# SwiGLU feed-forwards around a Hyena and windowed-attention mixer, with layer norms

A Trainium2 kernel in raw Bass, and a series of changes to it. Each change is traced through the code, then its result is given.

Weights stream as units: the sync engine loads each into one of two `raw` slots, the scalar engine rounds it into one (for a down unit, two) of four `ring_hi` slots, and Pool subtracts to get the remainder in `ring_lo`; the vector engine does this for unit 1 only. The tensor engine multiplies each tile of a unit as three products of high and low parts and hands ring slots back through `ring_freed`. Two feed-forwards enclose a mixer of Hyena long convolutions and windowed attention, and each of the three stages ends in a residual sum and a layer norm whose mean and variance are gathered in `ps[6]` and `ps[7]`. Counting semaphores such as `raw_loaded`, `unit_hi`, `unit_lo`, `squared` and `spec_ready` carry all order between engines.

## The inputs

The reference program's inputs, by name, type and shape:

~~~text
x: float32 [1, 512, 1024]
ln1_g: float32 [1, 1024]
ln1_b: float32 [1, 1024]
ffn1_w1: float32 [1, 1024, 2816]
ffn1_w3: float32 [1, 1024, 2816]
ffn1_w2: float32 [1, 2816, 1024]
w_in: float32 [1, 1024, 5120]
b_gate: float32 [1, 2048]
na_rpb: float32 [1, 8, 15, 31]
hy_short_w: float32 [1, 3, 1536]
hy_short_b: float32 [1, 1536]
hy_filt_w1: float32 [1, 33, 64]
hy_filt_b1: float32 [1, 64]
hy_filt_w2: float32 [1, 64, 64]
hy_filt_b2: float32 [1, 64]
hy_filt_w3: float32 [1, 64, 2048]
hy_filt_b3: float32 [1, 2048]
hy_filt_freq: float32 [1, 64]
hy_bias: float32 [1, 2, 512]
w_pa: float32 [1, 512, 1024]
w_pb: float32 [1, 512, 1024]
w_out: float32 [1, 1024, 1024]
ln2_g: float32 [1, 1024]
ln2_b: float32 [1, 1024]
ffn2_w1: float32 [1, 1024, 2816]
ffn2_w3: float32 [1, 1024, 2816]
ffn2_w2: float32 [1, 2816, 1024]
ln3_g: float32 [1, 1024]
ln3_b: float32 [1, 1024]
~~~

## The kernel

This version passes the check below. Parts that the changes do not touch are left out, as marked.

~~~python
from contextlib import ExitStack
import numpy as np
import concourse.bass as bass
from concourse import mybir
F32 = mybir.dt.float32
F32R = mybir.dt.float32r
ALU = mybir.AluOpType
ACT = mybir.ActivationFunctionType
AX = mybir.AxisListType
P = 128
D_MODEL, SEQ, D_FF = 1024, 512, 2816
GRID_W, KW, KH = 64, 16, 8
ROWS = SEQ // GRID_W
HEADS, HEAD_DIM = 8, 64
HY_WIDTH, HY_ORDER, EMB, HID = 512, 2, 33, 64
DEPTH = 1
ALPHA = (2 * DEPTH) ** 0.25
LN_EPS = 1e-5
DT = D_MODEL // P
FT = D_FF // P
CT = HY_WIDTH // P
TT = SEQ // P
HALF = SEQ // 2
UP_W = DT * P
DOWN_K = FT // 2
DOWN_W = DOWN_K * P
SLOTS = 4
UP_UNITS, DOWN_UNITS = 2 * FT, 2 * DT
FFN_UNITS = UP_UNITS + DOWN_UNITS
FFN_SLOTS = UP_UNITS + 2 * DOWN_UNITS
U_HYENA, U_Q, U_K, U_V, U_MIX, U_OUT = 0, 3 * CT, 4 * CT, 5 * CT, 6 * CT, 6 * CT + 3 * DT
MIX_UNITS = U_OUT + DT
RESIDUAL_TILES = DT
C_LN = 0
C_GATE = C_LN + 6 * DT
C_SW = C_GATE + 2 * DT
C_SB = C_SW + 9 * CT
C_HB = C_SB + 3 * CT
N_PARAM = C_HB + HY_ORDER * CT
SEG = (KH - 1) * (2 * KW - 1) + 2 * KW
BLOCKS = GRID_W // KW
KEYS = 2 * P
MASKED = -1e30
MAGIC = 1.5 * 2 ** 23
TWO_PI_PARTS = (6.28125, 0.0019350051879882812, 3.019916050561733e-07)
class Steps:
    def __init__(self, eng, sem):
        self.eng, self.sem, self.n, self.turn, self.first = eng, sem, 0, None, 0
    def then(self, ins):
        ins.then_inc(self.sem, 1)
        self.n += 1
        self.eng.wait_ge(self.sem, self.n if self.turn is None else self.turn + self.n)
    def loop(self, i, per_turn):
        self.turn, self.first, self.per_turn = i * per_turn, self.n, per_turn
    def end(self, turns):
        assert self.n - self.first == self.per_turn, (self.n - self.first, self.per_turn)
        self.n = self.first + turns * self.per_turn
        self.turn = None
def build(nc, xT, params, up1, down1, mix_units, up2, down2, ident, dft, feat, filt1, filt2, filt_cols,
          filt3, decay, rpb_seg, na_mask, out):
    with ExitStack() as ctx:
        base = (nc.sbuf_base + 63) // 64 * 64
        KB = 1024
        def at(name, shape, dt, offset):
            return nc.alloc_sbuf_tensor_at(name, shape, dt, offset=base + offset)
        def sem(name):
            return ctx.enter_context(nc.semaphore(name))
# ... lines 68 to 82 left out
        R = fixed + 3712 + 576
# ... lines 84 to 141 left out
        ps = [ctx.enter_context(nc.psum_tensor(f"ps{n}", [P, SEQ], F32)) for n in range(8)]
        MEAN, VAR = ps[6], ps[7]
# ... lines 144 to 181 left out
        SHIFT_TILES = 4
        SHIFT_AFTER = (6, 5, 6)
        UNIT0 = {"ffn1": 0, "mix": FFN_UNITS, "ffn2": FFN_UNITS + MIX_UNITS}
        SLOT0 = {"ffn1": 0, "mix": FFN_SLOTS, "ffn2": FFN_SLOTS + MIX_UNITS}
        def pad_of(n):
            return u_pad1 if n >= 8 and n % 2 == 0 else u_pad
        AHEAD = 3
        def used(phase, slots):
            return SLOTS + SLOT0[phase] + slots
        block = ctx.enter_context(nc.Block())
        @block.sync
        def _(sp):
            for q in range(4):
                if q < 2:
                    sp.dma_start(raw[:, q, 0:UP_W], up1[q]).then_inc(raw_loaded[q], 16)
                sp.dma_start(y[:, 2 * q:2 * q + 2, :], xT[:, 2 * q:2 * q + 2, :]).then_inc(x_loaded[q], 16)
            sp.dma_start(par[:], params).then_inc(small_loaded, 16)
# ... lines 199 to 202 left out
            sp.dma_start(f_cols[:], filt_cols).then_inc(filt_loaded, 16)
            def units(src, width, n, first):
                with sp.Fori(0, n // 2) as i:
                    for s in range(2):
                        sp.wait_ge(unit_lo, i * 2 + (first + s - 1))
                        sp.dma_start(raw[:, s, 0:width], src[i * 2 + s]).then_inc(raw_loaded[s], 16)
            def ffn(up, down, u0):
                skip = 2 if u0 == 0 else 0
                units(up[skip:], UP_W, UP_UNITS - skip, u0 + skip)
                units(down, DOWN_W, DOWN_UNITS, u0 + UP_UNITS)
# ... lines 213 to 218 left out
            sp.dma_start(decay_sb[:], decay).then_inc(mixer_loaded, 16)
            units(mix_units[4:U_MIX], UP_W, U_MIX - 4, u0 + 4)
            sp.wait_ge(spec_made, 8)
            sp.dma_start(seg_sb[:], rpb_seg).then_inc(na_loaded, 16)
            sp.dma_start(mask_sb[:], na_mask).then_inc(na_loaded, 16)
            units(mix_units[U_MIX:], UP_W, MIX_UNITS - U_MIX, u0 + U_MIX)
            ffn(up2, down2, UNIT0["ffn2"])
            for d in range(DT):
# ... lines 227 to 230 left out
        def _(pool):
            pool.sem_inc(ring_freed, SLOTS)
            def split(slot, width, raw_slot, unit):
                hi = ring_hi[:, slot * UP_W:slot * UP_W + width]
                lo = ring_lo[:, slot * UP_W:slot * UP_W + width]
                pool.wait_ge(unit_hi, unit + 1)
                pool.tensor_tensor(lo, raw[:, raw_slot, 0:width], hi.bitcast(F32), ALU.subtract
                                   ).then_inc(unit_lo, 1)
            def square_adds(n):
                for d in range(1, DT - 1):
                    pool.wait_ge(squared, n * DT + d + 1)
                    other = squares[:, 0, :] if d == 1 else square_sum[:]
                    if d > 1:
                        pool.wait_ge(square_added, n * (DT - 2) + d - 1)
                    pool.tensor_tensor(square_sum[:], other, squares[:, d % 2, :], ALU.add
                                       ).then_inc(square_added, 1)
            def centre(n):
                pool.wait_ge(offset_ready, 2 * n + 1)
                pool.wait_ge(squared, (n + 1) * DT)
                for d in range(DT // 2, DT):
                    pool.tensor_tensor(y[:, d, :], y[:, d, :], mean_left[:], ALU.subtract).then_inc(centred, 1)
            def up_units(n, unit0, first=0):
                with pool.Fori(first, n // SLOTS) as i:
                    for s in range(SLOTS):
                        split(s, UP_W, s % 2, i * SLOTS + (unit0 + s))
            def down_units(unit0):
                with pool.Fori(0, DOWN_UNITS // 2) as i:
                    for s in range(2):
                        split(2 * s, DOWN_W, s, i * 2 + (unit0 + s))
            split(0, UP_W, 0, 0)
            pool.wait_ge(unit_lo, 2)
            split(2, UP_W, 0, 2)
            split(3, UP_W, 1, 3)
            up_units(UP_UNITS, 0, first=1)
            down_units(UP_UNITS)
            square_adds(0)
            u0 = UNIT0["mix"]
            mix_lo_done = [0]
            def mix_lo(n):
                while mix_lo_done[0] <= n:
                    m = mix_lo_done[0]
                    split(m % SLOTS, UP_W, m % 2, u0 + m)
                    mix_lo_done[0] += 1
            def energy_tile(n):
                t, sq = n % TT, tap_sq[n % 2]
                pool.wait_ge(taps_hi_ready, 2 * n + 2)
                if t == 0 and n:
                    pool.wait_ge(energy_mm, 1)
                for way in range(2):
                    if t == 0 and way == 0:
                        continue
                    first = sq[:, 0, :] if t == 0 else energy[:]
                    if not (n == 0 and way == 1):
                        pool.wait_ge(energy_ready, 2 * n + way - 1 - (n // TT))
                    pool.tensor_tensor(energy[:], first, sq[:, way, :], ALU.add).then_inc(energy_ready, 1)
            def sin_terms(o, kt):
                zs = spec_z[:, kt, 1]
                if kt == 0:
                    pool.wait_ge(spec_freed, 12 + 4 * o)
                if o or kt:
                    pool.wait_ge(spec_made, 2 * (2 * o + kt))
                pool.tensor_tensor(prod[1][:], zs, spec_k[o][:, kt, 1], ALU.mult).then_inc(sin_products, 1)
                pool.tensor_tensor(zs, zs, spec_k[o][:, kt, 0], ALU.mult).then_inc(sin_products, 1)
            mix_lo(1)
            centre(0)
            mix_lo(3)
            pool.wait_ge(mixer_loaded, 48)
            pool.wait_ge(dft_hi_ready, 1)
            pool.tensor_tensor(dft_lo[:], dft_raw[:], dft_hi[:].bitcast(F32), ALU.subtract).then_inc(dft_ready, 1)
            for n in range(2 * TT):
                mix_lo(AHEAD + (n if n <= TT else (n + TT) // 2))
                energy_tile(n)
            mix_lo(AHEAD + TT + 2)
            for o in range(HY_ORDER):
                sin_terms(o, 0)
                mix_lo((12, 17)[o])
                sin_terms(o, 1)
                mix_lo((15, 19)[o])
            mix_lo(U_MIX + 3)
            pool.wait_ge(na_loaded, 32)
            pool.wait_ge(gated, 2 * CT)
            for h in range(HEADS):
                if h >= 2:
                    pool.wait_ge(scored, 2 * (h - 1))
                pos = 0
                for c0, cols in ((8, 8), (8, 8), (16, 16), (0, 16), (16, 16), (0, 16), (16, 8), (16, 8)):
# ... lines 317 to 319 left out
                    there = lambda t: t.rearrange("p a k -> p (a k)")[:, pos:pos + w].rearrange(
                        "p (r c) -> p r c", r=ROWS)
                    last = pool.tensor_tensor(there(bias_sb[:, h % 2]), seg, there(mask_sb[:]), ALU.add)
                    pos += w
                last.then_inc(bias_ready, 1)
            up_units(MIX_UNITS - U_MIX - 4, u0 + U_MIX + 4)
            square_adds(1)
            for n in range(SLOTS):
                if n == 2:
                    centre(1)
                split(n, UP_W, n % 2, UNIT0["ffn2"] + n)
            up_units(UP_UNITS, UNIT0["ffn2"], first=1)
            down_units(UNIT0["ffn2"] + UP_UNITS)
            square_adds(2)
            centre(2)
        @block.tensor
        def _(pe):
            def mm3(out_ps, lhs_hi, lhs_lo, rhs_hi, rhs_lo, start, stop, **kw):
                pe.matmul(out_ps, lhs_hi, rhs_hi, start=start, stop=False, **kw)
                pe.matmul(out_ps, lhs_hi, rhs_lo, start=False, stop=False, **kw)
                return pe.matmul(out_ps, lhs_lo, rhs_hi, start=False, stop=stop, **kw)
            def tile_of(slot, k):
                a = slot * UP_W + k * P
                return ring_hi[:, a:a + P], ring_lo[:, a:a + P]
            def unit_times(slot, out_ps, mov_hi, mov_lo, tiles=DT, first=0, start=True, stop=True):
                for k in range(tiles):
                    w_hi, w_lo = tile_of(slot, k + first)
                    last = mm3(out_ps, w_hi, w_lo, mov_hi(k), mov_lo(k), start and k == 0,
                               stop and k == tiles - 1)
                return last
            x_tile = (lambda k: x_hi[:, k, :], lambda k: x_lo[:, k, :])
            def first_pair(unit0, x_count):
                for k0 in range(0, DT, 2):
                    for s in range(2):
                        if k0 == 0:
                            pe.wait_ge(unit_lo, unit0 + s + 1)
                        for k in (k0, k0 + 1):
                            if s == 0:
# ... lines 358 to 362 left out
            def ffn_up(f, unit0, x_count):
                def turn(i, parts_of_turn):
                    for s in parts_of_turn:
                        if s % 2 == 0:
                            pe.wait_ge(up_freed, i * 2 + (f * FT + s // 2 + 1))
                        pe.wait_ge(unit_lo, i * SLOTS + (unit0 + s + 1))
                        unit_times(s, ps[s][:], *x_tile).then_inc(ring_freed, 1)
                pe.wait_ge(up_freed, f * FT + 1)
# ... lines 371 to 374 left out
            def ffn_down(f, r0, unit0):
                def out_tile(p, i=0):
                    pe.wait_ge(res_freed, i * 2 + (r0 + p + 1))
                    for half in range(2):
                        pe.wait_ge(unit_lo, i * 4 + (unit0 + 2 * p + half + 1))
                        for k in range(DOWN_K):
                            j = half * DOWN_K + k
                            if j == FT - 1:
                                pe.wait_ge(h_ready, (f + 1) * FT)
                            w_hi, w_lo = tile_of(2 * half, k)
                            last = mm3(ps[4 + p % 2][:], w_hi, w_lo, h_hi[:, j, :], h_lo[:, j, :],
                                       j == 0, j == FT - 1)
                        last.then_inc(ring_freed, 2)
                pe.wait_ge(h_ready, (f + 1) * FT - 1)
                with pe.Fori(0, DT // 2 - 1) as i:
                    for p in range(2):
                        out_tile(p, i)
                shift_sum(2 * f)
                if f == 0:
                    pe.wait_ge(hid_ready, 1)
                    pe.matmul(ps[7][0:HID, :], w_f2[:], hid1[:], start=True, stop=True).then_inc(hid_mm, 1)
                out_tile(DT - 2)
                out_tile(DT - 1)
            def shift_sum(n):
                pe.wait_ge(y_summed, n + 1)
                pe.matmul(MEAN[:], mean_of[:], y_sum[:], start=True, stop=True).then_inc(shift_mm, 1)
            def layer_norm(n):
                pe.wait_ge(c_summed, n + 1)
                pe.matmul(MEAN[:], mean_of[:], y_sum[:], start=True, stop=False)
                pe.wait_ge(square_added, (n + 1) * (DT - 2))
                pe.matmul(VAR[:], mean_of[:], square_sum[:], start=True, stop=False)
                pe.wait_ge(res_freed, 2 + (n + 1) * DT)
                pe.matmul(MEAN[:], mean_of[:], y[:, DT - 1, :], start=False, stop=True).then_inc(mean_ready, 1)
                pe.wait_ge(squared, (n + 1) * DT)
                pe.matmul(VAR[:], mean_of[:], squares[:, 1, :], start=False, stop=True).then_inc(var_ready, 1)
            pe.wait_ge(mean_set, 3)
            ffn_up(0, 0, 0)
            pe.wait_ge(filt_loaded, 64)
            pe.matmul(ps[7][0:HID, :], w_f1[:], feat_sb[:], start=True, stop=True).then_inc(hid_mm, 1)
            ffn_down(0, 0, UP_UNITS)
            layer_norm(0)
            u0 = UNIT0["mix"]
            def project(n):
                pe.wait_ge(proj_freed, n + 1)
                pe.wait_ge(unit_lo, u0 + n + 1)
                unit_times(n % SLOTS, ps[n % 2][:], *x_tile).then_inc(ring_freed, 1)
            def filter_tile(n):
                o, t = n // TT, n % TT
                if n >= 2:
                    pe.wait_ge(taps_made, n - 1)
                if n == TT:
                    pe.wait_ge(spec_freed, 4)
                tokens = hid[:, t * P:(t + 1) * P]
                for way in range(2):
                    col = (way * HY_ORDER + o) * HY_WIDTH
                    last = pe.matmul(ps[2 + 2 * (n % 2) + way][:], tokens, w_f3[:, col:col + HY_WIDTH],
                                     start=True, stop=True)
                last.then_inc(filt_mm, 1)
            def spectrum(v0, src, kinds):
# ... lines 434 to 444 left out
            taps = lambda rs, t: (taps_hi[:, rs, t, :], taps_lo[:, rs, t, :])
            z_of = lambda rs, t: (zy_hi[:, t, :], zy_lo[:, t, :])
            def energy_sum(o):
                pe.wait_ge(energy_ready, (2 * TT - 1) * (o + 1))
                for c in range(CT):
                    last = pe.matmul(ps[7][:, o * CT + c:o * CT + c + 1], energy[:, c * P:(c + 1) * P], mean_of[:, 0:1],
                                     start=True, stop=True)
                last.then_inc(energy_mm, 1)
# ... lines 453 to 462 left out
            def inverse(o, kt):
                for rs in range(2):
                    pe.wait_ge(spec_ready, 4 * o + 2 * kt + rs + 1)
                    for c in range(CT):
                        cols = slice(c * P, (c + 1) * P)
# ... lines 468 to 480 left out
            pe.wait_ge(ones_row, 1)
            pe.wait_ge(hid_ready, 2)
            pe.wait_ge(w_f3_ready, 1)
            filter_tile(0)
# ... lines 485 to 503 left out
            FILL = (((7, 8, 9), (10,), (11,)), ((12, 13, 14), (15,), (16, 17, 18, 19)))
# ... lines 505 to 577 left out
            with pe.Fori(0, 2) as i:
                for d in range(4):
                    b0 = 4 - 4 * (d % 2)
                    pe.wait_ge(m_made, i * 4 + (d + 1))
                    for m in range(3):
                        n = 3 * d + m
                        pe.wait_ge(unit_lo, i * 12 + (u0 + U_MIX + n + 1))
                        if m < 2:
                            last = unit_times(n % SLOTS, ps[b0 + m][:], *x_tile)
# ... lines 587 to 592 left out
            for d in range(DT):
                if d == 0:
                    pe.wait_ge(m_made, 2 + DT - 1)
                pe.wait_ge(res_freed, RESIDUAL_TILES + d + 1)
                pe.wait_ge(unit_lo, u0 + U_OUT + d + 1)
                for k in range(DT):
                    if d == 0:
# ... lines 600 to 610 left out
        def _(act):
            def split_x(pairs):
                for q in pairs:
                    act.wait_ge(x_loaded[q], 16)
                    for d in (2 * q, 2 * q + 1):
                        act.activation(x_hi[:, d, :], y[:, d, :], ACT.Copy).then_inc(x_hi_ready, 1)
            def unit_hi_of(width, slot, raw_slot, nth_load, slots_taken):
                act.wait_ge(raw_loaded[raw_slot], nth_load * 16)
                act.wait_ge(ring_freed, slots_taken)
                act.activation(ring_hi[:, slot * UP_W:slot * UP_W + width], raw[:, raw_slot, 0:width],
                               ACT.Copy).then_inc(unit_hi, 1)
            def up_hi(phase, n, i=0):
                unit_hi_of(UP_W, n % SLOTS, n % 2, i * 2 + (UNIT0[phase] // 2 + n // 2 + 1),
                           i * 4 + (SLOT0[phase] + n + 1))
            def down_hi(phase, n, i=0):
                unit_hi_of(DOWN_W, 2 * (n % 2), n % 2, i + ((UNIT0[phase] + UP_UNITS) // 2 + n // 2 + 1),
                           i * 4 + (SLOT0[phase] + UP_UNITS + 2 * (n + 1)))
            mix_hi_done = [0]
            def mix_hi(n):
                while mix_hi_done[0] <= min(n, MIX_UNITS - 1):
                    up_hi("mix", mix_hi_done[0])
                    mix_hi_done[0] += 1
            def ffn_up(f):
                phase = ("ffn1", "ffn2")[f]
                def tile(j, p, i):
                    act.wait_ge(ring_freed, i * 4 + used(phase, 2 * j + 2))
                    act.activation(act_gate[p], ps[2 * p][:], ACT.Silu).then_inc(gate_ready, 1)
                    act.wait_ge(up_freed, i * 2 + (2 + f * FT + j + 1))
                    act.activation(h_hi[:, i * 2 + j, :], h_prod[p], ACT.Copy).then_inc(h_hi_ready, 1)
                with act.Fori(0, FT // 2 - 1) as i:
                    for p in range(2):
                        up_hi(phase, 2 * p + AHEAD, i)
                        up_hi(phase, 2 * p + AHEAD + 1, i)
                        tile(p, p, i)
                up_hi(phase, UP_UNITS - 1)
                tile(FT - 2, 0, 0)
                down_hi(phase, 0)
                tile(FT - 1, 1, 0)
                down_hi(phase, 1)
                if f == 0:
                    act.wait_ge(arg_ready, 1)
                    act.activation(hid1[:], arg[:], ACT.Sin).then_inc(hid_ready, 1)
                with act.Fori(0, DOWN_UNITS // 2 - 1) as i:
                    for s in range(2):
                        down_hi(phase, 2 + s, i)
            def layer_norm(n, last):
                for d in range(DT):
                    if d < SHIFT_AFTER[n]:
                        act.wait_ge(shifted, sum(SHIFT_AFTER[:n]) + d + 1)
                    else:
                        act.wait_ge(res_freed, 2 + n * DT + d + 1)
                    if d >= 2:
                        act.wait_ge(square_added, n * (DT - 2) + max(d - 2, 1))
                    act.activation(squares[:, d % 2, :], y[:, d, :], ACT.Square).then_inc(squared, 1)
                    if n == 0 and d == SHIFT_AFTER[n] - 1:
                        act.wait_ge(arg_ready, 2)
                        act.activation(hid[0:HID, :], arg[:], ACT.Sin).then_inc(hid_ready, 1)
                    if d == DT - 2:
                        act.activation(one[:], mean_of[:, 0:1], ACT.Sqrt)
                        if n == 0:
                            mix_hi(1)
                        if n == 1:
                            up_hi("ffn2", 0)
                            up_hi("ffn2", 1)
                act.wait_ge(mean_ready, n + 1)
                act.activation(mean_left[:], MEAN[:], ACT.Copy).then_inc(offset_ready, 1)
                act.activation(offset_sq[:], MEAN[:], ACT.Square).then_inc(offset_ready, 1)
                act.wait_ge(var_eps, n + 1)
                act.activation(rstd[:], rstd[:], ACT.Sqrt).then_inc(std_ready, 1)
                if n == 0:
                    mix_hi(3)
                if n == 1:
                    up_hi("ffn2", 2)
                for d in range(DT):
                    b = par[:, (2 * n + 1) * DT + d:(2 * n + 1) * DT + d + 1]
                    act.wait_ge(scaled, n * DT + d + 1)
                    if last:
                        act.activation(y[:, d, :], y[:, d, :], ACT.Identity, bias=b).then_inc(final_ready, 1)
                    else:
                        act.activation(x_hi[:, d, :], y[:, d, :], ACT.Identity, bias=b).then_inc(x_hi_ready, 1)
# ... lines 691 to 696 left out
            act.wait_ge(small_loaded, 32)
            layer_norm(0, False)
            act.wait_ge(mixer_loaded, 48)
            act.activation(dft_hi[:], dft_raw[:], ACT.Copy).then_inc(dft_hi_ready, 1)
            act.wait_ge(mean_set, 3)
            def pad_part(n):
                part, c = n // CT, n % CT
                mix_hi(n + AHEAD)
                if n > 8:
                    act.wait_ge(conv_ready, n - 1)
# ... lines 707 to 716 left out
            def by_group(dst, bank):
                act.activation(dst[:, 0:P].rearrange("p (s r w) -> p s r w", s=2, w=8),
                               bank.rearrange("p (r s w) -> p s r w", s=8, w=8)[:, 0:8:7], ACT.Copy)
                return act.activation(dst[:, P:].rearrange("p (g r w) -> p g r w", g=3, w=KW),
                                      bank.rearrange("p (r w) -> p r w", w=GRID_W)[:, :, 8:56].rearrange(
                                          "p r (g w) -> p g r w", w=KW), ACT.Copy)
            def tap_hi(n):
                act.wait_ge(taps_made, n + 1)
                if n == TT:
                    act.wait_ge(spec_mm, 4)
                if n >= 2:
                    act.wait_ge(energy_ready, 2 * (n - 1) - 1 - (n - 2) // TT)
                act.activation(taps_hi[:, :, n % TT, :], tap_pm[n % 2][:], ACT.Copy).then_inc(taps_hi_ready, 1)
                act.activation(tap_sq[n % 2][:], tap_pm[n % 2][:], ACT.Square).then_inc(taps_hi_ready, 1)
            def spec_evac(v0):
                for v in range(v0, v0 + 4):
                    act.wait_ge(spec_mm, v + 1)
                    if v >= 1:
                        act.wait_ge(spec_freed, v)
                    act.activation(half_spec[:], ps[2 + 2 * (v % 2)][:], ACT.Copy).then_inc(spec_half, 1)
# ... lines 737 to 748 left out
            def product_hi(o, kt):
                for rs in range(2):
                    act.wait_ge(spec_made, 4 * o + 2 * kt + rs + 1)
                    if kt:
                        act.wait_ge(inv_mm, 2 * o + rs + 1)
                    act.activation(zy_hi[:, 2 * rs:2 * rs + 2, :], spec_z[:, kt, rs], ACT.Copy
                                   ).then_inc(spec_hi_ready, 1)
            def take_qk(n):
                m = n - 3 * CT
# ... lines 758 to 767 left out
            for o in range(HY_ORDER):
                for t in range(TT):
                    act.wait_ge(zt_ready, o * TT + t + 1)
                    act.activation(zy_hi[:, t, :], ps[6 + t % 2][:], ACT.Copy).then_inc(z_hi_ready, 1)
                if o == 0:
                    act.wait_ge(energy_eps, 1)
# ... lines 774 to 798 left out
            def exp_scores(h):
                act.wait_ge(max_ready, h + 1)
                for b in range(BLOCKS):
                    last = act.activation(probs[:, h % 3, b, :], probs[:, h % 3, b, :], ACT.Exp,
                                          bias=neg_max[:, h, b:b + 1], accum_out=row_sum[:, h, b:b + 1])
                    last.then_inc(exp_ready, 1)
# ... lines 805 to 835 left out
        def _(dve):
            step = Steps(dve, dve_step)
            dve.memset(mean_of[:], 1.0 / D_MODEL).then_inc(mean_set, 1)
            dve.memset(hid[HID:HID + 1, :], 1.0).then_inc(ones_row, 1)
            dve.memset(u_pad[:, 0:1], 0.0).then_inc(mean_set, 1)
            dve.memset(u_pad[:, SEQ + 1:SEQ + 2], 0.0).then_inc(mean_set, 1)
# ... lines 842 to 845 left out
            def ffn_up(f):
                with dve.Fori(0, FT // 2) as i:
                    for p in range(2):
                        dve.wait_ge(gate_ready, i * 2 + (f * FT + p + 1))
                        dve.tensor_tensor(h_prod[p], act_gate[p], ps[2 * p + 1][:], ALU.mult
                                          ).then_inc(up_freed, 1)
                        dve.wait_ge(h_hi_ready, i * 2 + (f * FT + p + 1))
                        dve.tensor_tensor(h_lo[:, i * 2 + p, :], h_prod[p], h_hi[:, i * 2 + p, :].bitcast(F32),
                                          ALU.subtract).then_inc(h_ready, 1)
            def residual(r0, scale, phase, slot0, slots):
                n = r0 // RESIDUAL_TILES
                S = SHIFT_AFTER[n]
                for d in range(DT):
                    if d < S:
                        dve.wait_ge(ring_freed, used(phase, slot0 + (d + 1) * slots))
                        dve.scalar_tensor_tensor(y[:, d, :], x_hi[:, d, :].bitcast(F32), scale,
                                                 ps[4 + d % 2][:], ALU.mult, ALU.add).then_inc(res_freed, 1)
                        dve.wait_ge(res_freed, 2 + r0 + d + 1)
                        step.then(dve.scalar_tensor_tensor(y[:, d, :], x_lo[:, d, :].bitcast(F32), scale,
                                                           y[:, d, :], ALU.mult, ALU.add))
# ... lines 866 to 873 left out
                    if d == S - 1:
# ... lines 875 to 879 left out
                        for e in range(S):
                            dve.tensor_tensor(y[:, e, :], y[:, e, :], shift[:], ALU.subtract).then_inc(shifted, 1)
                        dve.wait_ge(shifted, sum(SHIFT_AFTER[:n + 1]))
                        for e in range(S, DT):
                            last = dve.scalar_tensor_tensor(y[:, e, :], x_lo[:, e, :].bitcast(F32), scale,
# ... lines 885 to 891 left out
                    if d >= S:
                        dve.wait_ge(ring_freed, used(phase, slot0 + (d + 1) * slots))
                        dve.tensor_tensor(y[:, d, :], y[:, d, :], ps[4 + d % 2][:], ALU.add).then_inc(res_freed, 1)
                        if d < DT - 1:
                            dve.wait_ge(res_freed, 2 + r0 + d + 1)
                            last = dve.tensor_tensor(y_sum[:], y_sum[:], y[:, d, :], ALU.add)
                            if d == DT - 2:
# ... lines 899 to 901 left out
            def layer_norm(n, eps, last):
                def centre(d):
                    step.then(dve.tensor_tensor(y[:, d, :], y[:, d, :], mean_left[:], ALU.subtract))
                dve.wait_ge(offset_ready, 2 * n + 1)
                dve.wait_ge(squared, (n + 1) * DT)
                centre(0)
                dve.wait_ge(offset_ready, 2 * n + 2)
                dve.wait_ge(var_ready, n + 1)
                dve.scalar_tensor_tensor(rstd[:], VAR[:], eps, offset_sq[:], ALU.add, ALU.subtract
                                         ).then_inc(var_eps, 1)
                for d in range(1, DT // 2):
                    centre(d)
                dve.wait_ge(std_ready, n + 1)
                step.then(dve.reciprocal(rstd[:], rstd[:]))
                def low(d):
                    dve.wait_ge(x_hi_ready, (n + 1) * DT + d + 1)
                    b = par[:, (2 * n + 1) * DT + d:(2 * n + 1) * DT + d + 1]
                    dve.scalar_tensor_tensor(x_lo[:, d, :], y[:, d, :], b, x_hi[:, d, :].bitcast(F32),
                                             ALU.add, ALU.subtract).then_inc(x_ready, 1)
                for d in range(DT):
                    if d >= DT // 2:
                        dve.wait_ge(centred, n * (DT // 2) + d - DT // 2 + 1)
                    g = par[:, 2 * n * DT + d:2 * n * DT + d + 1]
                    dve.scalar_tensor_tensor(y[:, d, :], y[:, d, :], g, rstd[:], ALU.mult, ALU.mult
                                             ).then_inc(scaled, 1)
                    if d >= 1 and not last:
                        low(d - 1)
                if not last:
                    low(DT - 1)
            def sin_argument(n):
# ... lines 932 to 939 left out
                pi = 3.1415925
                dve.tensor_scalar(arg[:], arg[:], pi, -pi, ALU.min, ALU.max).then_inc(arg_ready, 1)
            for d in range(DT):
                if d == 2:
                    dve.wait_ge(unit_lo, 1)
                    dve.wait_ge(unit_hi, 2)
                    dve.tensor_tensor(ring_lo[:, UP_W:2 * UP_W], raw[:, 1, 0:UP_W],
                                      ring_hi[:, UP_W:2 * UP_W].bitcast(F32), ALU.subtract).then_inc(unit_lo, 1)
                dve.wait_ge(x_hi_ready, d + 1)
                dve.tensor_tensor(x_lo[:, d, :], y[:, d, :], x_hi[:, d, :].bitcast(F32), ALU.subtract
# ... lines 950 to 965 left out
            def sum_filters():
                dve.wait_ge(mixer_loaded, 48)
                w = HY_ORDER * HY_WIDTH
                step.then(dve.tensor_tensor(w_f3[:, 0:w], w_f3[:, 0:w], w_f3[:, w:], ALU.add))
                dve.scalar_tensor_tensor(w_f3[:, w:], w_f3[:, w:], -2.0, w_f3[:, 0:w], ALU.mult, ALU.add
                                         ).then_inc(w_f3_ready, 1)
# ... lines 972 to 986 left out
            def tap_low(n):
                dve.wait_ge(taps_hi_ready, 2 * n + 1)
                dve.tensor_tensor(taps_lo[:, :, n % TT, :], tap_pm[n % 2][:],
                                  taps_hi[:, :, n % TT, :].bitcast(F32), ALU.subtract).then_inc(taps_ready, 1)
            def kernel_energy():
                dve.wait_ge(energy_mm, 2)
                dve.tensor_scalar(kernel_scale[:].rearrange("p o c -> p (o c)"), ps[7][:, 0:HY_ORDER * CT],
                                  float(D_MODEL / 2 * SEQ ** 2), 1e-12 * SEQ ** 2, ALU.mult, ALU.add
                                  ).then_inc(energy_eps, 1)
            def spec_evac(v0, dst):
                for v in range(v0, v0 + 4):
                    kt, rs = (v - v0) // 2, v % 2
                    dve.wait_ge(spec_half, v + 1)
                    odd = ps[3 + 2 * rs][:]
                    dve.tensor_tensor(dst[:, kt, rs, 0, :], half_spec[:], odd, ALU.add)
                    if rs == 0:
                        last = dve.tensor_tensor(dst[:, kt, rs, 1, :], half_spec[:], odd, ALU.subtract)
                    else:
                        last = dve.tensor_tensor(dst[:, kt, rs, 1, :], odd, half_spec[:], ALU.subtract)
                    last.then_inc(spec_freed, 1)
            def product(o, kt):
                zr, zs = spec_z[:, kt, 0], spec_z[:, kt, 1]
                kr, ks = spec_k[o][:, kt, 0], spec_k[o][:, kt, 1]
                if kt == 0:
                    dve.wait_ge(spec_freed, 12 + 4 * o)
                step.then(dve.tensor_tensor(prod[0][:], zr, kr, ALU.mult))
                step.then(dve.tensor_tensor(prod[2][:], zr, ks, ALU.mult))
                for rs, src in ((0, prod[0]), (1, prod[2])):
                    dve.wait_ge(sin_products, 4 * o + 2 * kt + rs + 1)
                    if rs == 0:
                        step.then(dve.tensor_tensor(prod[0][:], prod[0][:], prod[1][:], ALU.subtract))
                    else:
                        step.then(dve.tensor_tensor(prod[2][:], prod[2][:], zs, ALU.add))
                    for odd in range(2):
                        op = ALU.add if odd == rs else ALU.subtract
                        last = dve.tensor_tensor(spec_z[:, kt, rs, odd, :], src[:, 0, :], src[:, 1, :], op)
                    last.then_inc(spec_made, 1)
                for rs in range(2):
                    dve.wait_ge(spec_hi_ready, 4 * o + 2 * kt + rs + 1)
                    part = slice(2 * rs, 2 * rs + 2)
                    dve.tensor_tensor(zy_lo[:, part, :], spec_z[:, kt, rs], zy_hi[:, part, :].bitcast(F32),
                                      ALU.subtract).then_inc(spec_ready, 1)
            def gate(o, c):
                z = parts[o][:, c, :]
                col = C_HB + o * CT + c
                step.then(dve.tensor_scalar(z, z, par[:, col:col + 1], None, ALU.mult))
                dve.wait_ge(inv_ready, o * CT + c + 1)
                step.then(dve.scalar_tensor_tensor(z, ps[2 + c][:], kernel_scale[:, o, c:c + 1], z,
                                                   ALU.mult, ALU.add))
                if o == 0:
                    dve.tensor_tensor(z1[:, c, :], z, z1[:, c, :], ALU.mult).then_inc(gated, 1)
                else:
                    last = dve.tensor_tensor(z0[:, c, :].rearrange("p (s two) -> p two s", two=2),
                                             z.rearrange("p (two s) -> p two s", two=2),
                                             part2[:, c, :].rearrange("p (two s) -> p two s", two=2), ALU.mult)
                    last.then_inc(gated, 1)
            sum_filters()
            for n in range(TT):
                short_conv(n)
                tap_tile(n)
                if n:
                    tap_low(n - 1)
            tap_low(TT - 1)
# ... lines 1050 to 1062 left out
            for o in range(HY_ORDER):
                for t in range(TT):
                    dve.wait_ge(z_hi_ready, o * TT + t + 1)
                    dve.tensor_tensor(zy_lo[:, t, :], ps[6 + t % 2][:], zy_hi[:, t, :].bitcast(F32),
                                      ALU.subtract).then_inc(z_ready, 1)
                if o == 0:
                    dve.wait_ge(energy_std, 1)
# ... lines 1070 to 1103 left out
            def softmax_back(h):
                dve.wait_ge(exp_ready, BLOCKS * (h + 1))
                step.then(dve.reciprocal(row_inv[:, h, :], row_sum[:, h, :]))
                for b in range(BLOCKS):
                    last = dve.tensor_scalar(probs[:, h % 3, b, :], probs[:, h % 3, b, :],
                                             row_inv[:, h, b:b + 1], None, ALU.mult)
                    if b % 2:
                        last.then_inc(prob_ready, 1)
            def ya_low(c):
                dve.wait_ge(ya_hi_ready, c + 1)
                dve.tensor_tensor(by_block(ya_lo, c), ps[6 + c % 2][:].rearrange(
                    "p (b r w) -> p b r w", b=BLOCKS, w=KW), by_block(ya_hi, c).bitcast(F32),
                    ALU.subtract).then_inc(ya_ready, 1)
            softmax_front(0)
            softmax_front(1)
# ... lines 1119 to 1139 left out
def _dft_tables():
    k = np.arange(HALF)[None, :]
    s = np.arange(HALF)[:, None]
    def angle(t):
        return np.pi * (((2 * k + 1) * t) % (4 * SEQ)) / (2 * SEQ)
    ce, se = np.cos(angle(2 * s)), np.sin(angle(2 * s))
    co, so = np.cos(angle(2 * s + 1)), np.sin(angle(2 * s + 1))
    tables = np.stack([ce, co, se, so, ce.T, se.T]).astype(np.float32)
    return np.ascontiguousarray(tables.reshape(6, 2, P, HALF).transpose(2, 0, 1, 3))
def _split_tokens():
    return np.concatenate([np.arange(0, SEQ, 2), np.arange(1, SEQ, 2)])
def _filter_features():
    t = np.linspace(0.0, 1.0, SEQ, dtype=np.float32)[:, None]
    bands = (EMB - 1) // 2
    w = (np.float32(2.0 * np.pi / SEQ) * np.arange(SEQ, dtype=np.float32))[:, None]
    f = np.linspace(1e-4, bands - 1, bands, dtype=np.float32)[None, :]
    z = np.concatenate([t, np.cos(f * w), -np.sin(f * w)], axis=-1).astype(np.float32)
    return np.ascontiguousarray(z[_split_tokens()].T)
def _decay():
    t = np.linspace(0.0, 1.0, SEQ, dtype=np.float32)[:, None]
    lo, hi = np.log(1e-2) / 1.5, np.log(1e-2) / 0.3
    deltas = np.abs(np.linspace(lo, hi, HY_WIDTH, dtype=np.float32))
    d = np.exp(-t * deltas).astype(np.float32)[_split_tokens()]
    return np.ascontiguousarray(d.reshape(TT, P, HY_WIDTH).transpose(1, 0, 2))
def _window_mask():
# ... lines 1165 to 1177 left out
    return np.ascontiguousarray(np.concatenate(out, axis=1).reshape(P, 3, KEYS).astype(np.float32))
def _col_tiles(w, first, n):
    kt = w.shape[0] // P
    t = w[:, first:first + n * P].reshape(kt, P, n, P)
    return np.ascontiguousarray(t.transpose(2, 1, 0, 3)).reshape(n, P, kt * P)
def _up_units(w1, w3):
    return np.ascontiguousarray(np.stack([_col_tiles(w1, 0, FT), _col_tiles(w3, 0, FT)], axis=1)
                                ).reshape(UP_UNITS, P, UP_W)
def _down_units(w2):
    t = w2.reshape(2, DOWN_K, P, DT, P).transpose(3, 0, 2, 1, 4)
    return np.ascontiguousarray(t).reshape(DOWN_UNITS, P, DOWN_W)
def _mixer_units(w_in, w_pa, w_pb, w_out):
    a_w, h_w = 3 * HEADS * HEAD_DIM, 3 * HY_WIDTH
    ga, gb = _col_tiles(w_in, a_w + h_w, DT), _col_tiles(w_in, a_w + h_w + D_MODEL, DT)
    pab = np.concatenate([_col_tiles(w_pa, 0, DT), _col_tiles(w_pb, 0, DT)], axis=2)
    gates = np.stack([ga, gb, pab], axis=1).reshape(3 * DT, P, UP_W)
    return np.ascontiguousarray(np.concatenate([
        _col_tiles(w_in, a_w, 3 * CT), _col_tiles(w_in, 0, CT), _col_tiles(w_in, 512, CT),
        _col_tiles(w_in, 1024, CT), gates,
        _col_tiles(w_out, 0, DT)], axis=0))
def _bias_segments(rpb):
    flat = np.pad(rpb.reshape(HEADS, -1), ((0, 0), (8, 8)))
    out = np.empty((P, HEADS, SEG), np.float32)
    for rq in range(ROWS):
        for cq in range(KW):
            a = 8 + (KH - 1 - rq) * (2 * KW - 1) + (7 - cq)
            out[rq * KW + cq] = flat[:, a:a + SEG]
    return out
def _columns(v):
    return np.asarray(v).reshape(-1, P).T
def kernel(**inputs):
# ... lines 1209 to 1234 left out
    args = [nc.dram_tensor(n, v.shape, mybir.dt.from_np(v.dtype), kind="ExternalInput").ap()
            for n, v in arrays.items()]
    args.append(nc.dram_tensor("out_yT", (P, DT, SEQ), F32, kind="ExternalOutput").ap())
# ... lines 1238 to 1241 left out
~~~

## The check

Each version is built for the chip and then run in the instruction-level simulator with its race detector on. The run must end, and the outputs must be finite and agree with the reference within bounds. A version can fail by a data race (a PSUM bank conflict among them), a semaphore race, a deadlock, NaN or inf, wrong values, a read of memory that it has not written, or a refusal by the build. The simulator fills memory that was never written with NaN and refuses most reads of bytes that still belong to an earlier tile.

## Change 1, to the kernel above

~~~diff
--- before.py
+++ after.py
@@ -258,7 +258,6 @@
                     for s in range(2):
                         split(2 * s, DOWN_W, s, i * 2 + (unit0 + s))
             split(0, UP_W, 0, 0)
-            pool.wait_ge(unit_lo, 2)
             split(2, UP_W, 0, 2)
             split(3, UP_W, 1, 3)
             up_units(UP_UNITS, 0, first=1)
~~~

The change removes Pool's `pool.wait_ge(unit_lo, 2)` between its splits of units 0 and 2, so the split of unit 2 no longer waits for the vector engine's split of unit 1. Two things are to be checked: whether `unit_lo` at 2 still implies that `ring_lo` slot 1 is written before `first_pair` reads it, and whether `raw[:, 1]` is reloaded only after the vector engine has read it.

`first_pair` waits at `pe.wait_ge(unit_lo, unit0 + s + 1)`, which is 2 for `unit0` 0 and `s` 1. Three early splits raise that count: Pool's of unit 0, the vector engine's of unit 1 into `ring_lo[:, UP_W:2 * UP_W]`, and Pool's of unit 2. The last now waits only for `unit_hi` 3. Unit 2 is loaded into raw slot 0 once `unit_lo` is 1, and its conversion asks for `raw_loaded[0]` at 32 and `ring_freed` at 3, which starts at 4. None of this involves the split of unit 1, so 2 can stand for units 0 and 2 with slot 1 unwritten.

The reload of `raw[:, 1]` uses the same number. In `units`, `first` is 2, so turn 0 waits for `unit_lo` 1, loads unit 2, waits for 2 and loads unit 3 into `raw[:, 1]`. Pool's split of unit 2 is not ordered behind that second wait. It can supply the 2 in place of the vector engine, and the DMA then overwrites `raw[:, 1]` while unit 1 is still to be read from it.

Verdict: it fails with a semaphore race.

Result: the version failed with a semaphore race.

~~~text
SemaphoreRace: Pool (I-366) increments semaphore 112:unit_lo from 2 to 3 and is not ordered after SP (I-5698)'s wait for it >= 2, which can be met by DVE (I-4748) (incremented it to 2) and also by this update: on hardware the wait may pass after either.
~~~

## Change 2, to the kernel above

~~~diff
--- before.py
+++ after.py
@@ -257,11 +257,7 @@
                 with pool.Fori(0, DOWN_UNITS // 2) as i:
                     for s in range(2):
                         split(2 * s, DOWN_W, s, i * 2 + (unit0 + s))
-            split(0, UP_W, 0, 0)
-            pool.wait_ge(unit_lo, 2)
-            split(2, UP_W, 0, 2)
-            split(3, UP_W, 1, 3)
-            up_units(UP_UNITS, 0, first=1)
+            up_units(UP_UNITS, 0)
             down_units(UP_UNITS)
             square_adds(0)
             u0 = UNIT0["mix"]
@@ -291,8 +287,6 @@
                     pool.wait_ge(spec_made, 2 * (2 * o + kt))
                 pool.tensor_tensor(prod[1][:], zs, spec_k[o][:, kt, 1], ALU.mult).then_inc(sin_products, 1)
                 pool.tensor_tensor(zs, zs, spec_k[o][:, kt, 0], ALU.mult).then_inc(sin_products, 1)
-            mix_lo(1)
-            centre(0)
             mix_lo(3)
             pool.wait_ge(mixer_loaded, 48)
             pool.wait_ge(dft_hi_ready, 1)
~~~

The change replaces Pool's opening splits with `up_units(UP_UNITS, 0)` and deletes `mix_lo(1)` and `centre(0)` before `mix_lo(3)`. Two things are to be checked: whether unit 1 is split and counted in `unit_lo` exactly once across Pool and the vector engine, and whether `centred` reaches the counts that the vector engine's `layer_norm(0)` awaits before Pool waits on `dft_hi_ready`.

`up_units(UP_UNITS, 0)` runs 44 // 4 = 11 turns of four splits, units 0 to 43. Turn 0 at `s` 1 is `split(1, UP_W, 1, 1)`: it writes columns 1024 to 2047 of `ring_lo` after `unit_hi` 2. The vector engine still holds its own subtraction into `ring_lo[:, UP_W:2 * UP_W]`, the same columns, behind `dve.wait_ge(unit_lo, 1)` and `dve.wait_ge(unit_hi, 2)`. Pool's split of unit 0 already gives `unit_lo` 1, so that wait does not cover Pool's next split. Two engines write slot 1 with no order between them, and `unit_lo` counts unit 1 twice: 61 after the first feed-forward, where `FFN_UNITS` is 60.

`centre(0)` held the four increments of `centred` that `layer_norm(0)` awaits from `d` 4. Pool now goes on to wait for `dft_hi_ready`. The scalar engine raises that after its `layer_norm(0, False)`, which waits for `scaled` 5; the vector engine raises `scaled` to 5 only after `centred` 1, so a circle closes. It lies behind the whole first feed-forward, while the double write is at its start and is met first.

Verdict: it fails with a data race.

Result: the version failed with a data race.

~~~text
RaceCondition: Single-core race (core 0)
WRITE(ring_lo_52) without proper synchronization with prior op WRITE(ring_lo_52) which is Pool instruction #7, but this WRITE is only synchronized with Pool instructions through #6.
Prior Instruction I-377 :  PL TensorTensor wait:S[unit_hi]>=R[Pool_tmp_374] out=[dt.float32r@ring_lo_52_set+1024:[[4096, 128], [1, 1024]]] in=[dt.float32@raw_53_set+1408:[[2816, 128], [1, 1024]], dt.float32@ring_hi_51_set+1024:[[4096, 128], [1, 1024]]] op=AluOpType.subtract  update:S[unit_lo]++1
Current Instruction I-4736 : DVE TensorTensor wait:S[unit_hi]>=2 out=[dt.float32r@ring_lo_52_set+1024:[[4096, 128], [1, 1024]]] in=[dt.float32@raw_53_set+1408:[[2816, 128], [1, 1024]], dt.float32@ring_hi_51_set+1024:[[4096, 128], [1, 1024]]] op=AluOpType.subtract  update:S[unit_lo]++1
~~~

## Change 3, to the kernel above

~~~diff
--- before.py
+++ after.py
@@ -401,10 +401,10 @@
             def layer_norm(n):
                 pe.wait_ge(c_summed, n + 1)
                 pe.matmul(MEAN[:], mean_of[:], y_sum[:], start=True, stop=False)
+                pe.wait_ge(res_freed, 2 + (n + 1) * DT)
+                pe.matmul(MEAN[:], mean_of[:], y[:, DT - 1, :], start=False, stop=True).then_inc(mean_ready, 1)
                 pe.wait_ge(square_added, (n + 1) * (DT - 2))
                 pe.matmul(VAR[:], mean_of[:], square_sum[:], start=True, stop=False)
-                pe.wait_ge(res_freed, 2 + (n + 1) * DT)
-                pe.matmul(MEAN[:], mean_of[:], y[:, DT - 1, :], start=False, stop=True).then_inc(mean_ready, 1)
                 pe.wait_ge(squared, (n + 1) * DT)
                 pe.matmul(VAR[:], mean_of[:], squares[:, 1, :], start=False, stop=True).then_inc(var_ready, 1)
             pe.wait_ge(mean_set, 3)
@@ -653,6 +653,9 @@
                 with act.Fori(0, DOWN_UNITS // 2 - 1) as i:
                     for s in range(2):
                         down_hi(phase, 2 + s, i)
+                if f == 0:
+                    act.wait_ge(arg_ready, 2)
+                    act.activation(hid[0:HID, :], arg[:], ACT.Sin).then_inc(hid_ready, 1)
             def layer_norm(n, last):
                 for d in range(DT):
                     if d < SHIFT_AFTER[n]:
@@ -662,9 +665,6 @@
                     if d >= 2:
                         act.wait_ge(square_added, n * (DT - 2) + max(d - 2, 1))
                     act.activation(squares[:, d % 2, :], y[:, d, :], ACT.Square).then_inc(squared, 1)
-                    if n == 0 and d == SHIFT_AFTER[n] - 1:
-                        act.wait_ge(arg_ready, 2)
-                        act.activation(hid[0:HID, :], arg[:], ACT.Sin).then_inc(hid_ready, 1)
                     if d == DT - 2:
                         act.activation(one[:], mean_of[:, 0:1], ACT.Sqrt)
                         if n == 0:
~~~

The change issues the tensor engine's closing `MEAN` matmul before the first `VAR` matmul, and moves the scalar engine's second `Sin` from among the squares to the end of `ffn_up(0)`. Two things are to be checked: whether `arg_ready` reaches 2 without any square of `layer_norm(0)`, and whether the `VAR` matmul writes `ps[7]` only after `sin_argument` has read the filter result there.

The second increment of `arg_ready` closes `sin_argument` on the vector engine. Its input is the `w_f2` matmul in `ffn_down(0)`, which follows `shift_sum(0)` and `hid_ready` 1; the scalar engine's first `Sin` gives that count ahead of its `down_hi` loop. The moved wait stands behind the loop, so all 16 down units are converted by then, and Pool splits them in `down_units` before `square_adds(0)`. The vector engine asks for `squared` in `layer_norm(0)`, at 8. The removed lines awaited `arg_ready` 2 before squares 6 and 7, so `sin_argument` lies ahead of that wait. `arg_ready` reaches 2 with `squared` at 0.

`VAR` is `ps[7]`. Its first matmul waits for `square_added` 6, and Pool's sixth add waits for `squared` 7. Every square is queued behind the moved wait for `arg_ready` 2, whose increment sits on the last instruction of `sin_argument`, after the read of `ps[7]` on a FIFO queue. The closing `MEAN` matmul writes `ps[6]`, another bank, and its `res_freed` 10 comes from residual tile 7, whose matmuls precede `layer_norm`.

Verdict: it passes the check.

Result: the version passed the check.
